# A change to a kernel

A Trainium2 kernel in raw Bass. Each change is traced through the code before it is run; then its result is given, and at the end why.

## The inputs

From the reference program:

~~~python
D_MODEL = 1024
BATCH = 1
SEQ = 128
DEPTH = 1
DEC_BATCH = 1
DEC_SEQ = 1024
PAST_LEN = 256
GRID_W = 64
CONV_W = D_MODEL // 2
DN_HEADS = 4
DK = 128
DV = 128
QK_W = DN_HEADS * DK
V_W = DN_HEADS * DV
D_MIX = CONV_W + V_W
D_FF = ((8 * D_MODEL // 3 + 127) // 128) * 128
CHUNK = 64
EPS = 1e-6
IN_COLS = 3 * CONV_W + 2 * QK_W + 2 * V_W + 4 * DN_HEADS
kernel_name = "hybrid_conv_gdn_diffusion_step"
_drawn_inputs = setup_inputs
def setup_inputs(seed: int = 0) -> dict:
    key = jax.random.key(seed)
    ks = jax.random.split(key, 24)
    nrm = lambda k, shape, s: jax.random.normal(k, shape, jnp.float32) * s
    dt = jnp.exp(jax.random.uniform(ks[10], (DEPTH, 2, DN_HEADS), jnp.float32,
                                    np.log(1e-3), np.log(1e-1)))
    return {
        "x_prompt": nrm(ks[0], (BATCH, SEQ, D_MODEL), 1.0),
        "x_sample": nrm(ks[1], (DEC_BATCH, DEC_SEQ, D_MODEL), 1.0),
        "state_deltanet": nrm(ks[2], (DEC_BATCH, DEPTH, 2, DN_HEADS, DK, DV), 0.3),
        "c": nrm(ks[3], (DEC_BATCH, D_MODEL), 1.0),
        "c_ctx": nrm(ks[4], (D_MODEL,), 1.0),
        "w_ada": nrm(ks[5], (DEPTH, D_MODEL, 6 * D_MODEL), 0.5 * D_MODEL ** -0.5),
        "b_ada": nrm(ks[6], (DEPTH, 6 * D_MODEL), 0.02),
        "norm1_w": 1.0 + nrm(ks[7], (DEPTH, D_MODEL), 0.02),
        "w_in": nrm(ks[8], (DEPTH, D_MODEL, IN_COLS), D_MODEL ** -0.5),
        "conv_a_w": nrm(ks[9], (DEPTH, 3, CONV_W), 0.5),
        "qkv_conv_w": nrm(ks[11], (DEPTH, 3, 2 * QK_W + V_W), 0.5),
        "a_log": jnp.log(jax.random.uniform(ks[12], (DEPTH, 2, DN_HEADS), jnp.float32, 1.0, 16.0)),
        "dt_bias": dt + jnp.log(-jnp.expm1(-dt)),
        "o_norm_w": 1.0 + nrm(ks[13], (DEPTH, DV), 0.02),
        "w_out": nrm(ks[14], (DEPTH, D_MIX, D_MODEL), D_MIX ** -0.5),
        "norm2_w": 1.0 + nrm(ks[15], (DEPTH, D_MODEL), 0.02),
        "w_up": nrm(ks[16], (DEPTH, D_MODEL, 2 * D_FF), D_MODEL ** -0.5),
        "ffn_conv_w": nrm(ks[17], (DEPTH, 3, 3, D_FF), 1.0 / 3.0),
        "w_down": nrm(ks[18], (DEPTH, D_FF, D_MODEL), D_FF ** -0.5),
        "final_norm_w": 1.0 + nrm(ks[19], (D_MODEL,), 0.02),
    }
def setup_inputs(seed=0):
    import zlib
    import numpy as np
    out = dict(_drawn_inputs(seed))
    spreads = {}
    factors = {'state_deltanet': 2.838, 'o_norm_w': 22.394, 'norm2_w': 8.0, 'final_norm_w': 8.153}
    for name, (base, spread) in spreads.items():
        noise = np.random.default_rng([zlib.crc32(name.encode()), seed]).standard_normal(out[name].shape)
        drawn = base * np.exp(spread * noise) if base else spread * noise
        out[name] = __import__('jax').numpy.asarray(drawn.astype(out[name].dtype))
    for name, factor in factors.items():
        out[name] = (out[name] * factor).astype(out[name].dtype)
    return out
~~~

## The kernel

This version passes the check below. Parts that the changes do not touch are left out, as marked.

~~~python
import numpy as np
import concourse.bass as bass
from concourse import mybir
from concourse.alu_op_type import AluOpType as ALU
F32 = mybir.dt.float32
F32R = mybir.dt.float32r
I32 = mybir.dt.int32
ACT = mybir.ActivationFunctionType
P = 128
D = 1024
KT = D // P
LAT, CTX = 1024, 128
T = LAT + CTX
TW = 384
NT = T // TW
LO = 2 * TW
GRID = 64
ROWS = LAT // GRID
# ... lines 19 to 38 left out
N_Z = N_QKV + N_AB + N_CONV + N_GATE
N_OUT = 8
GROUPS = 5
RAW = 4
# ... lines 43 to 45 left out
U_OUT = N_Z
U_FFN = U_OUT + N_OUT
U_TAIL = U_FFN + 1 + 12 * GROUPS
N_SPLIT = U_TAIL + 5
B_FFN = U_FFN
B_TAIL = B_FFN + 1 + 16 * GROUPS
# ... lines 52 to 71 left out
class Tally:
# ... lines 73 to 78 left out
    def value(self, n=None):
        n = self.n if n is None else n
        return n if self.i is None else self.i * self.per + n
# ... lines 82 to 87 left out
def build(nc, const, preds, xT, s0, wts, y_out, s_out, yc_d, g_d):
    BLK = T * 4
    at = [16512]
    def place(name, shape, dt, off=None):
        n = 4
        for s in shape[1:]:
            n *= s
        if off is None:
            off = at[0]
            at[0] += (n + 31) // 32 * 32
        return nc.alloc_sbuf_tensor_at(name, shape, dt, offset=off)
# ... lines 99 to 106 left out
    raw = place("raw", [P, RAW, D], F32)
    wH = place("wH", [P, 2, D], F32R)
    wL = place("wL", [P, 2, D], F32R)
    R0 = at[0]
    def blk(n):
        return R0 + n * BLK
# ... lines 113 to 121 left out
    ZS, ZC = ROWS * (GRID + 2), CTX + 2
    zp = place("zp", [P, ZS + ZC], F32, blk(28))
# ... lines 124 to 128 left out
    araw = place("araw", [P, ARAW, D], F32, blk(24))
# ... lines 130 to 172 left out
    gbA = [place(f"gbA{k}", [P, 2 * H, CH], F32, o + k % 2 * 2 * H * CH * 4)
           for k, o in enumerate((blk(30) - 4 * H * CH * 4, ) * 2 + (spare, ) * 2)]
    assert blk(28) + (ZS + ZC) * 4 + 4 * H * CH * 4 <= blk(30)
# ... lines 176 to 203 left out
        dl[d]["rs"] = put(f"rs{d}", [P, H])
    TX = put("TX", [P, H, CH])
    qsq = ptmp[:].rearrange("p a (b n) -> p (a b) n", n=P)
    oTok = place("oTok", [P, TT_, H, P], F32, blk(28))
    ycA = place("ycA", [P, 4, T], F32R, blk(12))
    ycB = place("ycB", [P, 4, T], F32R, blk(24))
    oH = place("oH", [P, H, T], F32R, blk(0))
    oL = place("oL", [P, H, T], F32R, blk(4))
    pH = place("pH", [P, 4, T], F32R, blk(24))
    pL = place("pL", [P, 4, T], F32R, blk(28))
# ... lines 214 to 219 stand in the diff
    ss2 = place("ss2", [P, T], F32, blk(30))
    ss3 = place("ss3", [P, T], F32, blk(5))
    sq3 = place("sq3", [P, 2, T], F32, blk(0))
    rstd3 = place("rstd3", [P, T], F32, blk(2))
    sqr3 = place("sqr3", [P, KT, T - LO], F32, blk(8))
    ps = nc.alloc_psum_tensor("ps", [P, 8, 512], F32)
    def ada_bank(m):
        return 5 if m == 1 else 6
    def mat(name):
        k = C_MAT + MATS.index(name) * P
        return cst[:, k:k + P]
    def bank3(side, n):
        return ps[:, 3 * side + n, 0:TW]
# ... lines 233 to 236 left out
    names = ("cst_in mat_in x_in0 x_in1 x_in2 x_in3 s0_in0 s0_in1 st_out0 st_out1 bias_set z_init ffn_init oz "
             "wh_ready wl_ready ada_used modrow_ready modps_ready sc_zero mod_ready tok_ps tok_done tok_out0 tok_out1 ssk_done sc_ready sq_ready "
             "sq_used sq_last sqr_ready sqr_used blk_first res_first res_last y_sent st_done rstd_ready u_ready hH_ready hL_ready blk_done side_free0 side_free1 conv_step "
# ... lines 240 to 244 left out
    steps = ("r_mask q_decayed o_sq o_scaled gb_exp r_exp ke vnew tt_off tt_low o_ln o_rs o_add "
             "y_val tt_diag tx_diag z_copy state pt vb o_red o_sum o_final ks qs ty ds out trq q_sq q_sum qk fin zz tt21").split()
    s = {n: nc.alloc_semaphore(n) for n in names + steps + [f"{n}_{d}" for n in loaded for d in range(2)]}
    raw_in = [nc.alloc_semaphore(f"raw_in{k}") for k in range(RAW)]
    ada_in = [nc.alloc_semaphore(f"ada_in{k}") for k in range(ARAW)]
    side_free = [s["side_free0"], s["side_free1"]]
    def units(eng, lo, hi, body):
        n = (hi - lo) // 4
        if n > 1:
            with eng.Fori(0, n) as i:
                for u in range(4):
                    body(i * 4 + (lo + u), lo + u, i)
        else:
            n = 0
        for w in range(lo + 4 * n, hi):
            body(w, w, 0)
    def landed(w4, i):
        return (i + (w4 // RAW + 1)) * 16
# ... lines 263 to 286 left out
    FIRST, REST = ((0, LO, 0),), ((LO, LAT, 0), (LAT, T, 1))
    END_SIDE = (B_TAIL + 3 + 6) % 2
# ... lines 289 to 302 left out
    with nc.Block() as block:
        @block.sync
        def _(sp):
            sp.dma_start(cst[:, 0:C_MAT], const[:, 0:C_MAT]).then_inc(s["cst_in"], 16)
            def load(w, w4, i):
                u = w - N_ADA if isinstance(w, int) else len(ORDER)
                src = N_ADA + ORDER[u] if u < len(ORDER) else w
                sp.dma_start(raw[:, w4 % RAW, :], wts[src]).then_inc(raw_in[w4 % RAW], 16)
# ... lines 311 to 325 left out
            def after_split(w, w4, i):
                sp.wait_ge(s["wl_ready"], w - RAW - N_ADA + 1)
# ... lines 328 to 343 left out
            for w in range(RAW):
                load(N_ADA + w, w, 0)
            for g in range(8):
                for a in range(16 + 4 * g, 20 + 4 * g):
                    ada_load(a)
                after_split(N_ADA + RAW + g, RAW + g, 0)
            ahead = N_ADA + U_OUT + 2 + RAW
            for v in range(RAW + 8, U_OUT + 2 + RAW):
# ... lines 352 to 369 left out
                for t in {20: (4,), 21: (5, 6), 22: (7,), 23: (8,)}.get(v, ()):
                    sp.wait_ge(s["level_done"], t - 3)
                    level_load(t)
                for t in {20: (2,), 21: (3, 4), 22: (5, 6), 23: (7,), 24: (8,), 25: (9, 10)}.get(v, ()):
# ... lines 374 to 380 left out
            sp.wait_ge(side_free[(N_Z - 1) % 2], (N_Z - 1) // 2 + 1)
# ... lines 382 to 428 left out
            for d in range(2):
                seen(sp, "tt_diag", d, TT_)
                seen(sp, "ks", d, LAST)
# ... lines 432 to 441 left out
            units(sp, ahead, N_UNITS, after_split)
            for b in range(KT):
                sp.wait_ge(s["y_ready"], b + 1)
                sp.dma_start(y_out[:, b, 0:LO], X[:, b, 0:LO]).then_inc(s["y_sent"], 16)
            for b in range(0, KT, 2):
                sp.wait_ge(s["y_ready"], KT + b + 1)
                sp.dma_start(y_out[:, b, LO:T], X[:, b, LO:T]).then_inc(s["y_sent"], 16)
# ... lines 449 to 486 left out
        def delta_act(act):
            A = nc.scalar.activation
            def first_out(d, x):
                seen(act, "out", d, x + 1)
                done(A(oTok[:, tile_of(d, x)], heads(bank_of(d)[2]), ACT.Copy), "o_add")
# ... lines 492 to 500 left out
            def key_end(d, y):
# ... lines 502 to 505 left out
                for h in range(H):
                    last = A(b["ke"][y % 2][:, h, :], b["kv"][:, h, :], ACT.Copy,
                             scale=SC[:, t, d, KE + h:KE + h + 1])
                done(last, "ke")
            def new_values(d, x):
                seen(act, "ty", d, x + 1)
                done(A(dl[d]["Y"][:], heads(bank_of(d)[0]), ACT.Copy, scale=(-1.0 if x < LAST else 1.0)), "vnew")
            for x in range(-1, TT_):
# ... lines 514 to 528 left out
                if y < TT_:
# ... lines 530 to 532 left out
                    for d in range(2):
# ... lines 534 to 536 left out
                        for c in range(2):
                            r = slice(CH * c + Q * d, CH * c + Q * d + Q)
                            f = slice(CH * c + Q - Q * d, CH * c + 2 * Q - Q * d)
                            A(b["TT"][y % 2][r, :, f], ps[r, 1, o:o + P].rearrange("p (h n) -> p h n", h=H), ACT.Copy,
# ... lines 541 to 543 left out
                        done(A(TX[r, :, f], ps[r, 1, o:o + P].rearrange("p (h n) -> p h n", h=H), ACT.Copy, scale=-1.0),
# ... lines 545 to 560 left out
                if x == LAST:
                    seen(act, "out", 1, TT_)
                    done(A(oTok[:, LAST], heads(bank_of(0)[2]), ACT.Copy), "o_add")
                if y < TT_:
                    for d in range(2):
# ... lines 566 to 568 left out
                        done(A(dl[d]["TT"][y % 2][own, :, other], src, ACT.Copy, scale=-1.0), "tt_low")
            log_mean(0, 4)
            root(0, 4)
        def delta_dve(dve):
            V = nc.vector
            def wanted(d, x):
                b, t = dl[d], tile_of(d, x)
                seen(dve, "ks", d, x + 1)
                seen(dve, "vb", d, x + 1)
                for h in range(H):
                    last = V.scalar_tensor_tensor(b["Y"][:, h, :], heads(bank_of(d)[0])[:, h, :],
                                                  SC[:, t, d, BG + h:BG + h + 1], b["vb"][:, h, :], ALU.mult, ALU.subtract)
# ... lines 581 to 692 left out
        def delta_pe(pe):
# ... lines 694 to 698 left out
            def by_head(k, left, right, start=True, stop=True):
                for h in range(H):
                    last = M(ps[:, k, h * P:h * P + P], left(h), right(h), start=(start if start is not None else h == 0),
                             stop=(stop if stop is not None else h == H - 1))
                return last
            def with_state(d, x):
# ... lines 705 to 708 left out
                done(by_head(bank_of(d)[0], lambda h: QKV[:, H + h, t * P:t * P + P], lambda h: b["S"][:, h, :]), "ks")
# ... lines 710 to 834 left out
                    third_products(y)
                if scan:
                    within(0, x)
                if pre:
                    query_rows(y)
                if scan:
                    within(1, x)
                if pre:
                    fourth_products(y)
        @block.gpsimd
# ... lines 845 to 852 stand in the diff
            def level_sum(t):
                r = gbA[t % 4]
                pool.wait_ge(s[f"level_in{t % 4}"], 32 * (t // 4 + 1))
                nc.gpsimd.tensor_tensor(r[:], r[:], per_head(cst[:, C_BELOW:C_BELOW + CH], 2 * H),
                                        ALU.add).then_inc(s["level_mask"], 1)
                pool.wait_ge(s["level_mask"], 2 * t + 1)
                pool.wait_ge(s["sc_tab"], 1)
                nc.gpsimd.tensor_tensor(r[:], r[:], along(la[:, t, :], CH), ALU.add).then_inc(s["level_mask"], 1)
                pool.wait_ge(s[f"low_in{t % 2}"], 16 * (t // 2 + 1))
                pool.wait_ge(s["level_mask"], 2 * t + 2)
# ... lines 863 to 865 left out
            for j in range(4):
                for k in range(3):
                    w = U_CONV + 3 * j + k
                    low(w + 2, w + 2)
                    if k == 2:
                        pool.wait_ge(s["yc_high"], j + 1)
                        nc.gpsimd.tensor_tensor(ycL[:], ccb[:], ycH[:].bitcast(F32), ALU.subtract).then_inc(s["yc_low"], 1)
                    for t in LEVEL_TILES.get(w + 2, ()):
                        level_sum(t)
            for g in range(N_GATE):
                w = U_GATE + g
                low(w + 2, w + 2)
                if g < N_GATE - 1:
# ... lines 879 to 885 stand in the diff
                                        ALU.subtract).then_inc(s["pL_ready"], 1)
            low(U_FFN + 2, U_FFN + 2)
            with pool.Fori(0, GROUPS) as g:
                u0 = U_FFN + 1
                for f in range(4):
                    low(g * 12 + (u0 + 2 * f + 2), u0 + 2 * f + 2)
                    low(g * 12 + (u0 + 2 * f + 3), u0 + 2 * f + 3)
                    if f < 3:
                        p_low(f, f, g * 4 + (f + 1))
                for j in range(4):
                    low(g * 12 + (u0 + 8 + j + 2), u0 + 8 + j + 2)
            for u in range(U_TAIL + 2, N_SPLIT - 1):
                low(u, u)
            p_low(0, 0, 4 * GROUPS + 1)
            low(N_SPLIT - 1, N_SPLIT - 1)
        @block.scalar
        def _(act):
# ... lines 903 to 906 left out
            for k, col in enumerate((C_C, C_CC)):
                last = A(scT[:, :, k], cst[:, col:col + KT], ACT.Tanh, scale=0.5)
            last.then_inc(s["act_step"], 1)
            def ada_rows(m):
# ... lines 911 to 913 left out
                A(modrow[:, m % 2, :], ps[:, ada_bank(m), :], ACT.Copy).then_inc(s["modrow_ready"], 1)
            astep = Tally(s["act_step"])
            astep.n = 1
            def square(k, b, sqb, total):
                if k == 0:
                    act.wait_ge(s[f"x_in{b // 2}"], 16)
                else:
                    xb = (U_OUT, B_TAIL + 3)[k - 1] + b
                    act.wait_ge(side_free[xb % 2], xb // 2 + 1)
                if b >= 3:
                    act.wait_ge(s["sq_used"], 6 * k + b - 2)
                if b < KT - 1:
                    A(sqb[:, b % 2, :] if b else total[:], X[:, b, :], ACT.Square).then_inc(s["sq_ready"], 1)
                else:
                    for n in range(NT):
                        c = slice(n * TW, n * TW + TW)
                        A(sqb[:, b % 2, c], X[:, b, c], ACT.Square).then_inc(s["sq_last"], 1)
            def norm_rstd(k, rs, side):
                for n in range(NT):
                    act.wait_ge(s["st_done"], NT * k + n + 1)
                    last = A(rs[:, n * TW:n * TW + TW], bank3(side, n), ACT.Ln, scale=1.0 / D, bias=biases[:, 0:1])
# ... lines 935 to 937 left out
            def square_first(k, b, sqb, total):
                if k == 1:
                    act.wait_ge(s["res_first"], b - 5)
                else:
                    xb = B_TAIL + 3 + b
                    act.wait_ge(side_free[xb % 2], xb // 2 + 1)
                if b >= 3:
                    act.wait_ge(s["sq_used"], 6 * k + b - 2)
                if b < KT - 1:
                    A(sqb[:, b % 2, 0:LO] if b else total[:, 0:LO], X[:, b, 0:LO], ACT.Square).then_inc(s["sq_ready"], 1)
                else:
                    for n in range(2):
                        c = slice(n * TW, n * TW + TW)
                        A(sqb[:, b % 2, c], X[:, b, c], ACT.Square).then_inc(s["sq_last"], 1)
            def square_rest(k, b, dst):
                if k == 1:
                    act.wait_ge(side_free[(U_OUT + b) % 2], (U_OUT + b) // 2 + 1)
                else:
                    act.wait_ge(s["res_last"], b + 1)
                last = k == 1 and b == KT - 1
                A(dst, X[:, b, LO:T], ACT.Square).then_inc(s["sq_last" if last else "sqr_ready"], 1)
            def ln_early(col):
                A(biases[:, col:col + 1], biases[:, 2:3], ACT.Ln)
            def log_part(k, rs, side, ns):
                for n in ns:
                    act.wait_ge(s["st_done"], NT * k + n + 1)
                    last = A(rs[:, n * TW:n * TW + TW], bank3(side, n), ACT.Ln, scale=1.0 / D, bias=biases[:, 0:1])
                astep.inc(last)
            def root_part(rs, ns):
                act.wait_ge(s["act_step"], astep.value())
                c = slice(ns[0] * TW, (ns[-1] + 1) * TW)
                A(rs[:, c], rs[:, c], ACT.Exp, scale=-0.5).then_inc(s["rstd_ready"], 1)
            def high_part(b, base, cols):
                act.wait_ge(s["u_ready"], base + b + 1)
                for lo, hi, which in cols:
                    last = A(hH[b][:, lo:hi], ub2[:, b % 2, lo:hi], ACT.Identity, bias=mod[:, 24 + b, which:which + 1])
                last.then_inc(s["hH_ready"], 1)
# ... lines 975 to 978 left out
                    A(hH[b][:, 0:LAT], ubuf[:, b % 2, 0:LAT], ACT.Identity, bias=mod[:, shift * 8 + b, 0:1])
                    A(hH[b][:, LAT:T], ubuf[:, b % 2, LAT:T], ACT.Identity,
                      bias=mod[:, shift * 8 + b, 1:2]).then_inc(s["hH_ready"], 1)
            for b in range(4):
                square(0, b, sq, ss)
            ada_rows(0)
            for b in range(4, KT):
                square(0, b, sq, ss)
            norm_rstd(0, rstd, 0)
# ... lines 988 to 994 stand in the diff
            def evac_rows(side, dst_s, dst_c, row):
                per = TW // GRID
                for n in range(NT):
                    rows = min(per, ROWS - n * per)
                    A(dst_s[:, row + n * per:row + n * per + rows, 1:GRID + 1],
                      bank3(side, n)[:, 0:rows * GRID].rearrange("p (r c) -> p r c", c=GRID), ACT.Copy)
                return A(dst_c[:, 1:CTX + 1], bank3(side, NT - 1)[:, LAT - (NT - 1) * TW:TW], ACT.Copy)
            zs = zp[:, 0:ZS].rearrange("p (r c) -> p r c", c=GRID + 2)
            zc = zp[:, ZS:ZS + ZC]
            act.wait_ge(s["z_init"], 1)
            def token_major(n):
# ... lines 1006 to 1011 left out
                copied = A(stage[n % 2][:], heads(6), ACT.Copy)
# ... lines 1013 to 1020 left out
            def tokens(b, lo, hi):
                for n in TOKENS.get(b + 1, ())[lo:hi]:
                    token_major(n)
            def qkv_block(b):
                act.wait_ge(s["blk_done"], b + 1)
                high(b + 2, b + 2, 0)
                if b == U_AB:
                    for n in range(NT):
                        last = A(abT[:, n * TW:n * TW + TW], bank3(b % 2, n)[0:16], ACT.Copy)
                    last.then_inc(side_free[b % 2], 1)
# ... lines 1031 to 1034 left out
                evac_rows(b % 2, zs, zc, 0).then_inc(side_free[b % 2], 1)
# ... lines 1036 to 1056 left out
            def table_sums():
# ... lines 1058 to 1060 left out
                A(GT[:, 1, :], ps[:, 7, 0:72], ACT.Copy)
                A(gB[:].rearrange("p t c -> p (t c)"), ps[:, 7, 72:144], ACT.Copy)
# ... lines 1063 to 1073 left out
            def table_rows():
                act.wait_ge(s["g_pe"], 2)
                A(grow[:].rearrange("p k n -> p (k n)"), ps[0:TT_ * 8, 7, 0:2 * P], ACT.Copy).then_inc(s["g_act"], 1)
# ... lines 1077 to 1090 left out
            for j in range(4):
                for k in range(3):
                    b = U_CONV + 3 * j + k
                    act.wait_ge(s["blk_done"], b + 1)
                    high(b + 2, b + 2, 0)
                    if k == 0:
                        if j:
                            act.wait_ge(s["yc_out1"], 16 * j)
                        for n in range(NT):
                            last = A(ccb[:, n * TW:n * TW + TW], bank3(b % 2, n), ACT.Copy)
                        last.then_inc(side_free[b % 2], 1)
                    for t in LEVEL_TILES.get(b + 1, ()):
                        level_exp(t)
                    tokens(b, 0, 4)
                    if k == 2:
                        act.wait_ge(side_free[b % 2], b // 2 + 1)
# ... lines 1107 to 1109 left out
                        A(ycH[:], ccb[:], ACT.Copy).then_inc(s["yc_high"], 1)
            for g in range(N_GATE):
                b = U_GATE + g
                act.wait_ge(s["blk_done"], b + 1)
                high(b + 2, b + 2, 0)
# ... lines 1115 to 1117 left out
                if g:
                    act.wait_ge(side_free[(b - 1) % 2], (b - 1) // 2 + 1)
                for n in range(NT):
                    last = A(tb[:, n * TW:n * TW + TW], bank3(b % 2, n), ACT.Tanh, scale=0.5)
                last.then_inc(s["tanh_done"], 1)
            act.wait_ge(side_free[(N_Z - 1) % 2], (N_Z - 1) // 2 + 1)
            act.dma_start(g_d[:, N_GATE - 1, :], acc[:]).then_inc(s["gate_last"], 16)
            act.wait_ge(s["gate_last"], 16)
            delta_act(act)
            seen(act, "o_final", 0, 5)
            seen(act, "o_final", 1, 4)
            for h in range(H):
                A(oH[:, h, :].rearrange("p (t n) -> p t n", n=P), oTok[:, :, h, :], ACT.Copy).then_inc(s["mixH"], 1)
            for b in range(U_OUT, U_FFN):
# ... lines 1132 to 1155 stand in the diff
            gs = G[:, 0:GS].rearrange("p (r c) -> p r c", c=GRID + 2)
            gc = G[:, GS:GS + ZC]
            act.wait_ge(s["ffn_init"], 1)
            def gt_block(f, side):
                if not isinstance(f, int) or f:
                    act.wait_ge(s["fc_done"], f)
                evac_rows(side, gs, gc, 1).then_inc(side_free[side], 1)
            def gelu(f, f4):
                act.wait_ge(s["fc_done"], f + 1)
                A(fa[:, f4 % 2, :], fa[:, f4 % 2, :], ACT.Gelu_apprx_tanh).then_inc(s["gelu_done"], 1)
            def p_high(f, f4, slot, side, nfree):
                act.wait_ge(side_free[side], nfree)
                A(pH[:, slot, :], fa[:, f4 % 2, :], ACT.Copy).then_inc(s["pH_ready"], 1)
            act.wait_ge(s["blk_done"], B_FFN + 1)
            high(U_FFN + 2, U_FFN + 2, 0)
            gt_block(0, B_FFN % 2)
            with act.Fori(0, GROUPS) as g:
                ub0, b0 = U_FFN + 1, B_FFN + 1
                for f in range(4):
                    act.wait_ge(s["blk_done"], g * 16 + (b0 + 2 * f + 1))
                    high(g * 12 + (ub0 + 2 * f + 2), ub0 + 2 * f + 2, g * 3)
# ... lines 1177 to 1179 left out
                    high(g * 12 + (ub0 + 2 * f + 3), ub0 + 2 * f + 3, g * 3)
                    p_high(g * 4 + f, f, f, (b0 + 2 * f + 1) % 2, g * 8 + ((b0 + 2 * f + 1) // 2 + 1))
                for j in range(4):
                    act.wait_ge(s["blk_done"], g * 16 + (b0 + 8 + 2 * j + 2))
                    high(g * 12 + (ub0 + 8 + j + 2), ub0 + 8 + j + 2, g * 3)
            f0 = 4 * GROUPS
            act.wait_ge(s["blk_done"], B_TAIL + 1)
            high(U_TAIL + 2, U_TAIL + 2, 0)
            gelu(f0, f0)
            gt_block(f0 + 1, B_TAIL % 2)
            act.wait_ge(s["blk_done"], B_TAIL + 2)
            high(U_TAIL + 3, U_TAIL + 3, 0)
            p_high(f0, f0, 0, (B_TAIL + 1) % 2, (B_TAIL + 1) // 2 + 1)
            gelu(f0 + 1, f0 + 1)
# ... lines 1194 to 1202 stand in the diff
                square_rest(2, b, sqr3[:, b, :])
                if b == 3:
                    ln_early(7)
            log_part(2, rstd3, END_SIDE, (2,))
            root_part(rstd3, (2,))
            for b in range(1, KT, 2):
                act.wait_ge(s["y_ready"], KT + b + 1)
                act.dma_start(y_out[:, b, LO:T], X[:, b, LO:T]).then_inc(s["y_sent"], 16)
        @block.vector
        def _(dve):
# ... lines 1213 to 1222 left out
            for k, col in enumerate((C_C, C_CC)):
# ... lines 1224 to 1238 left out
            def norm_apply(k, scl, ubuf, rs, shift):
                dve.wait_ge(s["rstd_ready"], k + 1)
                def u_of(b):
                    if b >= 2:
                        dve.wait_ge(s["hL_ready"], 8 * k + b - 1)
                    for which, (lo, hi) in enumerate(((0, LAT), (LAT, T))):
# ... lines 1245 to 1248 left out
                for b in range(KT):
# ... lines 1250 to 1253 left out
                    for which, (lo, hi) in enumerate(((0, LAT), (LAT, T))):
                        last = V.scalar_tensor_tensor(hL[b][:, lo:hi], ubuf[:, b % 2, lo:hi],
                                                      mod[:, shift * 8 + b, which:which + 1],
                                                      hH[b][:, lo:hi].bitcast(F32), ALU.add, ALU.subtract)
                    last.then_inc(s["hL_ready"], 1)
            def add_square(k, b, sqb, total):
# ... lines 1260 to 1262 left out
                V.tensor_tensor(total[:], total[:], sqb[:, b % 2, :], ALU.add).then_inc(s["sq_used"], 1)
# ... lines 1264 to 1269 left out
            dve.wait_ge(s["hL_ready"], 8)
            V.memset(zp[:], 0.0).then_inc(s["z_init"], 1)
            zs = zp[:, 0:ZS].rearrange("p (r c) -> p r c", c=GRID + 2)
            zc = zp[:, ZS:ZS + ZC]
# ... lines 1274 to 1285 left out
            def qkv_block(b, chain):
                o, p = ORDER[b], (b if b < U_AB else b - 1)
                dve.wait_ge(side_free[b % 2], b // 2 + 1)
# ... lines 1289 to 1299 left out
            def table_alpha():
# ... lines 1301 to 1312 left out
                V.scalar_tensor_tensor(gL[:], ab[:, :, 0:8], 0.0, gL[:], ALU.min, ALU.subtract)
# ... lines 1314 to 1318 left out
            def table_fields():
                dve.wait_ge(s["g_act"], 5)
                rows4 = lambda k: GT[:, k, :].rearrange("p (t d h) -> p t d h", d=2, h=H)
                for d in range(2):
                    V.scalar_tensor_tensor(field(NG)[:, :, d], lnk[:], -0.5, rows4(1)[:, :, d], ALU.mult, ALU.subtract)
# ... lines 1324 to 1332 left out
            for b in range(U_CONV):
# ... lines 1334 to 1344 left out
                for n in TOKENS.get(b + 1, ()):
# ... lines 1346 to 1392 left out
            def eliminate(gs, j):
# ... lines 1394 to 1399 left out
                for g in gs:
                    dve.wait_ge(lane[g].sem, lane[g].value())
                    lane[g].inc(V.tensor_tensor(held[g][:, 0:k, k:Q], held[g][:, 0:k, k:Q], tmp(g), ALU.subtract))
# ... lines 1403 to 1411 left out
            def solve_lanes(b):
# ... lines 1413 to 1415 left out
                for c in range(*columns.get(b, (0, 0))):
# ... lines 1417 to 1419 left out
            for j in range(4):
                b = U_CONV + 3 * j
                dve.wait_ge(s["qkv_done"], N_QKV)
                for t in LEVEL_TILES.get(b + 1, ()):
                    level(t)
                solve_lanes(b)
                dve.wait_ge(side_free[b % 2], b // 2 + 1)
# ... lines 1427 to 1429 left out
                per = TW // GRID
                for n in range(NT):
                    rows = min(per, ROWS - n * per)
                    V.tensor_tensor(zs[:, n * per:n * per + rows, 1:GRID + 1],
                                    bank3(b % 2, n)[:, 0:rows * GRID].rearrange("p (r c) -> p r c", c=GRID),
                                    ccb[:, n * TW:n * TW + rows * GRID].rearrange("p (r c) -> p r c", c=GRID), ALU.mult)
                V.tensor_tensor(zc[:, 1:CTX + 1], bank3(b % 2, NT - 1)[:, TW - CTX:TW], ccb[:, LAT:T],
                                ALU.mult).then_inc(side_free[b % 2], 1)
                dve.wait_ge(side_free[b % 2], b // 2 + 1)
                dve.wait_ge(s["qkv_done"], N_QKV)
                if j:
                    dve.wait_ge(side_free[(b - 2) % 2], (b - 2) // 2 + 1)
                for t in LEVEL_TILES.get(b + 1, ()):
# ... lines 1443 to 1448 left out
                for n in range(NT):
                    last = V.tensor_tensor(ccb[:, n * TW:n * TW + TW], bank3(b % 2, n), acc[:, n * TW:n * TW + TW],
                                           ALU.mult)
                last.then_inc(side_free[b % 2], 1)
                for t in LEVEL_TILES.get(b + 1, ()):
                    level(t)
                solve_lanes(b)
            for g in range(N_GATE):
# ... lines 1457 to 1460 left out
                else:
                    dve.wait_ge(side_free[(b - 1) % 2], (b - 1) // 2 + 1)
                for n in range(NT):
                    last = V.scalar_tensor_tensor(acc[:, n * TW:n * TW + TW], tb[:, n * TW:n * TW + TW], 1.0,
                                                  bank3(b % 2, n), ALU.add, ALU.mult)
                last.then_inc(side_free[b % 2], 1)
                solve_lanes(b)
            delta_dve(dve)
            for h in range(H):
                dve.wait_ge(s["mixH"], h + 1)
                V.tensor_tensor(oL[:, h, :].rearrange("p (t n) -> p t n", n=P), oTok[:, :, h, :],
                                oH[:, h, :].bitcast(F32).rearrange("p (t n) -> p t n", n=P),
                                ALU.subtract).then_inc(s["mixL"], 1)
            def residual(b, side, ob, gate):
                xs = (lambda lo, hi: X[:, ob, lo:hi])
                for n in range(NT):
                    lo, hi = n * TW, min((n + 1) * TW, LAT)
                    last = V.scalar_tensor_tensor(xs(lo, hi), bank3(side, n)[:, 0:hi - lo], mod[:, gate * 8 + ob, 0:1],
                                                  xs(lo, hi), ALU.mult, ALU.add)
                last = V.scalar_tensor_tensor(xs(LAT, T), bank3(side, NT - 1)[:, TW - CTX:TW],
                                              mod[:, gate * 8 + ob, 1:2], xs(LAT, T), ALU.mult, ALU.add)
                last.then_inc(side_free[side], 1)
            def residual_first(side, ob, gate):
                for n in range(2):
                    c = slice(n * TW, n * TW + TW)
                    last = V.scalar_tensor_tensor(X[:, ob, c], bank3(side, n), mod[:, gate * 8 + ob, 0:1], X[:, ob, c],
                                                  ALU.mult, ALU.add)
                return last
            def residual_rest(bank, ob, gate):
                for lo, hi, which in REST:
                    last = V.scalar_tensor_tensor(X[:, ob, lo:hi], ps[:, bank, lo - LO:hi - LO],
                                                  mod[:, gate * 8 + ob, which:which + 1], X[:, ob, lo:hi], ALU.mult, ALU.add)
                return last
            def add_first(k, b, sqb, total):
# ... lines 1495 to 1497 left out
                V.tensor_tensor(total[:, 0:LO], total[:, 0:LO], sqb[:, b % 2, 0:LO], ALU.add).then_inc(s["sq_used"], 1)
            def add_rest(src, total):
                dve.wait_ge(s["sqr_ready"], 1)
                V.tensor_tensor(total[:, LO:T], total[:, LO:T], src, ALU.add).then_inc(s["sqr_used"], 1)
            def scaled(b, base, cols):
                if b >= 2:
                    dve.wait_ge(s["hL_ready"], base + b - 1)
# ... lines 1505 to 1508 left out
            def low_part(b, base, cols):
                dve.wait_ge(s["hH_ready"], base + b + 1)
                dve.wait_ge(s["u_ready"], base + b + 1)
                for lo, hi, which in cols:
                    last = V.scalar_tensor_tensor(hL[b][:, lo:hi], ub2[:, b % 2, lo:hi], mod[:, 24 + b, which:which + 1],
                                                  hH[b][:, lo:hi].bitcast(F32), ALU.add, ALU.subtract)
                last.then_inc(s["hL_ready"], 1)
            for ob in range(KT - 2):
                b = U_OUT + ob
                dve.wait_ge(s[f"x2_in{ob // 2}"], 16)
                if ob > 1:
                    add_square(1, ob - 1, sq2, ss2)
                dve.wait_ge(s["blk_done"], b + 1)
                residual(b, b % 2, ob, 2)
            for d in range(2):
                dve.wait_ge(s[f"st_out{d}"], 16)
            V.memset(G[:], 0.0).then_inc(s["ffn_init"], 1)
            add_square(1, KT - 3, sq2, ss2)
            dve.wait_ge(s[f"x2_in{KT // 2 - 1}"], 16)
            dve.wait_ge(s["blk_first"], 1)
            residual_first((U_FFN - 2) % 2, KT - 2, 2).then_inc(s["res_first"], 1)
            add_first(1, KT - 2, sq2, ss2)
            dve.wait_ge(s["blk_first"], 2)
# ... lines 1532 to 1546 stand in the diff
            for b in range(1, KT):
                if b + 1 < KT:
                    scaled(b + 1, 8, FIRST)
                low_part(b, 8, FIRST)
            dve.wait_ge(s["rstd_ready"], 3)
            scaled(0, 16, REST)
            for b in range(KT):
                if b + 1 < KT:
                    scaled(b + 1, 16, REST)
                low_part(b, 16, REST)
            gs = G[:, 0:GS].rearrange("p (r c) -> p r c", c=GRID + 2)
            gc = G[:, GS:GS + ZC]
            fch = Tally(s["dve_step"])
            def conv9(f, f4, side, nfree, beside=None):
                dve.wait_ge(side_free[side], nfree)
# ... lines 1562 to 1585 left out
            def product(f, f4, side, ndone):
                dve.wait_ge(s["gelu_done"], f + 1)
                dve.wait_ge(s["blk_done"], ndone)
                for n in range(NT):
                    last = V.tensor_tensor(fa[:, f4 % 2, n * TW:n * TW + TW], fa[:, f4 % 2, n * TW:n * TW + TW],
                                           bank3(side, n), ALU.mult)
                last.then_inc(side_free[side], 1)
            def p_low(f4, slot, nhigh):
                dve.wait_ge(s["pH_ready"], nhigh)
                V.tensor_tensor(pL[:, slot, :], fa[:, f4 % 2, :], pH[:, slot, :].bitcast(F32),
                                ALU.subtract).then_inc(s["pL_last"], 1)
# ... lines 1597 to 1625 left out
            for ob in range(KT):
                b = B_TAIL + 3 + ob
                if ob == KT - 1:
                    add_first(2, KT - 2, sq3, ss3)
                dve.wait_ge(s["blk_first"], 2 + ob + 1)
                residual_first(b % 2, ob, 5).then_inc(side_free[b % 2], 1)
                if 1 < ob < KT - 1:
                    add_first(2, ob - 1, sq3, ss3)
            def last_third(ob):
                dve.wait_ge(s["blk_done"], B_TAIL + 3 + ob + 1)
                residual_rest((2, 6, 7)[ob % 3], ob, 5).then_inc(s["res_last"], 1)
# ... lines 1637 to 1642 left out
            for b in range(KT):
                final(b, 0, LO)
# ... lines 1645 to 1648 left out
            for b in range(KT):
                final(b, LO, T)
        @block.tensor
        def _(pe):
# ... lines 1653 to 1670 left out
            def stats(k, total, last_sq, side):
                pe.wait_ge(s["sq_used"], 6 * k + 6)
                for n in range(NT):
                    M(bank3(side, n), mat("ones"), total[:, n * TW:n * TW + TW], start=True, stop=False)
                for n in range(NT):
                    pe.wait_ge(s["sq_last"], NT * k + n + 1)
                    M(bank3(side, n), mat("ones"), last_sq[:, n * TW:n * TW + TW], start=False,
                      stop=True).then_inc(s["st_done"], 1)
            pe.wait_ge(s["sc_ready"], 2)
            for a in range(14):
                ada_unit(a)
            turn(0)
            pe.wait_ge(s["mat_in"], 16)
            stats(0, ss, sq[:, 1, :], 0)
            for a in range(14, 2 * KT):
# ... lines 1686 to 1701 stand in the diff
                    lhs = left(w, k)
                    for n in ns:
                        c = slice(n * TW, n * TW + TW)
                        out = bank3(side, n) if bank is None else ps[:, bank, 0:TW]
                        last = M(out, lhs, rh[:, c], start=(k == 0 and not lo), stop=(lo and k == kts - 1))
                        if not lo:
                            M(out, lhs, rl[:, c], start=False, stop=False)
                return last
            def product_block(side, kts, left, right, ready):
                for k in range(kts):
                    ready(k)
                    last = product_step(side, k, kts, left, right)
                last.then_inc(s["blk_done"], 1)
# ... lines 1715 to 1721 stand in the diff
                    pe.wait_ge(side_free[free[0]], free[1])
                product_block(free[0], KT, w_of(u4), of or h_of, ready)
            def model_pair(u, b, ready, of=None):
                for k in range(KT):
                    ready(k)
                    for o in range(2):
                        if k == 0:
                            pe.wait_ge(s["wl_ready"], u + o + 1)
                            if b + o >= 2:
                                pe.wait_ge(side_free[(b + o) % 2], (b + o) // 2)
# ... lines 1732 to 1738 left out
            def first_pair(k):
                pe.wait_ge(s["hL_ready"], k + 1)
# ... lines 1741 to 1762 left out
            def table_turn():
                pe.wait_ge(side_free[U_AB % 2], U_AB // 2 + 1)
# ... lines 1765 to 1769 left out
            def table_sums():
                pe.wait_ge(s["g_dve"], 4)
                for d in range(2):
                    for k, m in enumerate((("UI", "LS"), ("LI", "US"))[d]):
# ... lines 1774 to 1794 left out
            def beside(u, k):
                for n, slot in zip(TOKENS.get(u, ()), TOKEN_SLOT.get(len(TOKENS.get(u, ())), ())):
# ... lines 1797 to 1804 left out
                for n, t in enumerate(LEVEL_TILES.get(u, ())):
# ... lines 1806 to 1809 left out
            for b in (N_Z - 2, N_Z - 1):
                pe.wait_ge(side_free[b % 2], b // 2 + 1)
# ... lines 1812 to 1841 left out
            model_pair(U_OUT, U_OUT, mix_ready, mix_of)
            for u in range(U_OUT + 2, U_FFN - 2):
                model_block(u, u, (u % 2, u // 2), no_wait, mix_of)
            def first_tokens(u, b, k, of):
                if k == 0:
                    pe.wait_ge(s["wl_ready"], u + 1)
                    pe.wait_ge(side_free[b % 2], b // 2)
                return product_step(b % 2, k, KT, w_of(u), of, (0, 1))
            for u in (U_FFN - 2, U_FFN - 1):
                for k in range(KT):
                    last = first_tokens(u, u, k, mix_of)
                last.then_inc(s["blk_first"], 1)
            for u in (U_FFN - 2, U_FFN - 1):
                for k in range(KT):
                    last = product_step(u % 2, k, KT, w_of(u), mix_of, (2,))
# ... lines 1857 to 1869 stand in the diff
                    last = product_step((B_FFN + o) % 2, k, KT, w_of(U_FFN + o), h_of, (2,))
                last.then_inc(s["blk_done"], 1)
            def p_of(k):
                return pH[:, k, :], pL[:, k, :]
            def down(u, u4, b, bdyn, fis, width, nlow, nlast, first):
                left = lambda o: lambda w, k: w[:, u4 % 2, (k * width + o) * P:(k * width + o) * P + P]
                pe.wait_ge(s["wl_ready"], u + 1)
                if first:
                    pe.wait_ge(s["pL_ready"], nlow)
                    for o in range(2):
                        pe.wait_ge(side_free[(b + o) % 2], bdyn + (b + o) // 2)
# ... lines 1881 to 1885 left out
                for o in range(2 if first else 0, width):
                    pe.wait_ge(side_free[(b + o) % 2], bdyn + (b + o) // 2)
                    product_block((b + o) % 2, fis, left(o), p_of, no_wait)
            with pe.Fori(0, GROUPS) as g:
                for k in range(1, 8):
                    u, b = U_FFN + 1 + k, B_FFN + 1 + k
                    model_block(g * 12 + u, u, (b % 2, g * 8 + b // 2), no_wait)
                for j in range(4):
                    u, b = U_FFN + 9 + j, B_FFN + 9 + 2 * j
                    down(g * 12 + u, u, b, g * 8, 4, 2, g * 3 + 3, g + 1, j == 0)
                u, b = U_FFN + 13, B_FFN + 17
# ... lines 1897 to 1902 left out
            pe.wait_ge(s["wl_ready"], u + 1)
            pe.wait_ge(s["pL_ready"], 3 * GROUPS + 1)
            for ob in range(2):
                pe.wait_ge(side_free[(b + ob) % 2], (b + ob) // 2)
                product_step((b + ob) % 2, 0, 2, last_left(ob), p_of, (0, 1))
            pe.wait_ge(s["pL_last"], GROUPS + 1)
            for ob in range(KT):
                if ob == 4:
                    pe.wait_ge(s["wl_ready"], u + 2)
                if ob > 1:
                    pe.wait_ge(side_free[(b + ob) % 2], (b + ob) // 2)
                    product_step((b + ob) % 2, 0, 2, last_left(ob), p_of, (0, 1))
                product_step((b + ob) % 2, 1, 2, last_left(ob), p_of, (0, 1)).then_inc(s["blk_first"], 1)
            def rest_sum(ob):
                pe.wait_ge(s["sqr_ready"], 1 + ob + 1)
                return M(bank3(END_SIDE, 2), mat("ones"), sqr3[:, ob, :], start=(ob == 0), stop=(ob == KT - 1))
            for ob in range(KT):
                if ob >= 3:
                    pe.wait_ge(s["res_last"], ob - 2)
# ... lines 1922 to 1929 stand in the diff
                last = rest_sum(ob)
            last.then_inc(s["st_done"], 1)
def kernel(x_prompt, x_sample, state_deltanet, c, c_ctx, w_ada, b_ada, norm1_w, w_in, conv_a_w, qkv_conv_w,
           a_log, dt_bias, o_norm_w, w_out, norm2_w, w_up, ffn_conv_w, w_down, final_norm_w):
    import concourse.bacc as bacc
    from concourse.bass_utils import run_bass_kernel_spmd
    f = lambda a: np.asarray(a, dtype=np.float32)
    cols = lambda a: f(a).reshape(-1, P).T
    mats, preds, ind = constants()
    rep = lambda a: np.broadcast_to(f(a).reshape(1, -1), (P, 2 * H))
# ... lines 1940 to 1950 left out
    cw = D // 2
    us = [wa[k * P:k * P + P, m * D:m * D + D] for m in range(6) for k in range(KT)]
    blk = lambda lo: unit(wi[:, lo:lo + P])
# ... lines 1954 to 1977 left out
    args = [nc.dram_tensor(k, v.shape, dts.get(k, F32), kind="ExternalInput").ap() for k, v in ins.items()]
# ... lines 1979 to 1984 left out
    yt = r["y"].transpose(1, 0, 2).reshape(D, T).T
    return (np.ascontiguousarray(yt[LAT:])[None], np.ascontiguousarray(yt[:LAT])[None],
            np.ascontiguousarray(r["st"].transpose(1, 2, 0, 3))[None, None])
~~~

## The check

Each version is built for the chip and then run in the instruction-level simulator with its race detector on. The run must end, and the outputs must be finite and agree with the reference within bounds. A version can fail by a data race, a semaphore race, a deadlock, NaN or inf, wrong values, a read of memory that it has not written, or a refusal by the build. The simulator fills memory that was never written with NaN and refuses most reads of bytes that still belong to an earlier tile. The race detector takes semaphore waits and drains, with what follows from them, as order. Queue order serves between TensorE's matmuls and transposes, except in the row-tile case below; on another engine it does not order a compute instruction's write after an earlier compute instruction's read, whatever the distance. It also counts as data races, when nothing orders them, two engines on one PSUM bank and 32-partition quadrant, reads included; two matmuls from different row tiles of one tiling mode into one bank and quadrant; and two Pool instructions in which different Q7 cores both read or both write the same 16 partitions, the cores being counted from each operand's start partition. A wait on an engine's compute instruction covers its earlier compute instructions. Most reads of SBUF or PSUM bytes last written under another tensor's name are refused, padding included.

## Change 1, to the kernel above

~~~diff
--- before.py
+++ after.py
@@ -214,6 +214,13 @@
     GS = (ROWS + 2) * (GRID + 2)
     G = place("G", [P, GS + ZC], F32, blk(32))
     fa = place("fa", [P, 2, T], F32, blk(32) + ((GS + ZC) * 4 + 31) // 32 * 32)
+    fa_at = blk(32) + ((GS + ZC) * 4 + 31) // 32 * 32
+    w_late = [[place(f"w{x}_late{o}", [P, D], F32R, (229344 - 2 * BLK, fa_at)[o] + k * D * 4) for o in range(2)]
+              for k, x in enumerate("HL")]
+    def weight(k, u4):
+        if U_FFN - 2 <= u4 < U_FFN:
+            return w_late[k][u4 - U_FFN + 2][:, :]
+        return (wH, wL)[k][:, u4 % 2, :]
     sq2 = place("sq2", [P, 2, T], F32, blk(28))
     rstd2 = place("rstd2", [P, T], F32, blk(31))
     ub2 = place("ub2", [P, 2, T], F32, 229344 - 2 * BLK)
@@ -845,8 +852,8 @@
         def _(pool):
             def low(u, u4):
                 pool.wait_ge(s["wh_ready"], u + 1)
-                nc.gpsimd.tensor_tensor(wL[:, u4 % 2, :], raw[:, u4 % RAW, :],
-                                        wH[:, u4 % 2, :].bitcast(F32), ALU.subtract).then_inc(s["wl_ready"], 1)
+                nc.gpsimd.tensor_tensor(weight(1, u4), raw[:, u4 % RAW, :],
+                                        weight(0, u4).bitcast(F32), ALU.subtract).then_inc(s["wl_ready"], 1)
             low(0, 0)
             low(1, 1)
             units(pool, 2, U_CONV + 2, lambda u, u4, i: low(u, u4))
@@ -879,7 +886,8 @@
                     pool.wait_ge(side_free[w % 2], w // 2 + 1)
                     pool.dma_start(g_d[:, g, :], acc[:]).then_inc(s["gate_out"], 16)
             delta_pool(pool)
-            units(pool, U_OUT + 2, U_FFN + 2, lambda u, u4, i: low(u, u4))
+            for u in range(U_OUT + 2, U_FFN + 2):
+                low(u, u)
             def p_low(f, slot, cnt):
                 pool.wait_ge(s["pH_ready"], cnt)
                 nc.gpsimd.tensor_tensor(pL[:, slot, :], fa[:, f % 2, :], pH[:, slot, :].bitcast(F32),
@@ -988,7 +996,7 @@
             ada_rows(1)
             def high(u, u4, i):
                 act.wait_ge(raw_in[u4 % RAW], landed(u4, i))
-                A(wH[:, u4 % 2, :], raw[:, u4 % RAW, :], ACT.Copy).then_inc(s["wh_ready"], 1)
+                A(weight(0, u4), raw[:, u4 % RAW, :], ACT.Copy).then_inc(s["wh_ready"], 1)
             high(0, 0, 0)
             high(1, 1, 0)
             norm_high(0, ub, 0)
@@ -1132,24 +1140,24 @@
                 if b < U_FFN - 2:
                     act.wait_ge(s["blk_done"], b + 1)
                     high(b + 2, b + 2, 0)
+                if U_FFN - 4 <= b < U_FFN - 2:
+                    high(b + 4, b + 4, 0)
+                if b < U_FFN - 2:
                     square(1, b - U_OUT, sq2, ss2)
             square_first(1, KT - 2, sq2, ss2)
             ln_early(4)
             square_first(1, KT - 1, sq2, ss2)
             log_part(1, rstd2, 1, (0, 1))
             root_part(rstd2, (0, 1))
+            high_part(0, 8, FIRST)
             square_rest(1, KT - 2, sq2[:, 0, LO:T])
             ln_early(5)
-            for b in range(2):
-                high_part(b, 8, FIRST)
+            high_part(1, 8, FIRST)
+            square_rest(1, KT - 1, sq2[:, 1, LO:T])
             act.wait_ge(s["blk_done"], U_FFN)
-            high(U_FFN + 1, U_FFN + 1, 0)
-            square_rest(1, KT - 1, sq2[:, 1, LO:T])
-            high_part(2, 8, FIRST)
             log_part(1, rstd2, 1, (2,))
-            high_part(3, 8, FIRST)
             root_part(rstd2, (2,))
-            for b in range(4, KT):
+            for b in range(2, KT):
                 high_part(b, 8, FIRST)
             for b in range(KT):
                 high_part(b, 16, REST)
@@ -1194,9 +1202,10 @@
             act.wait_ge(s["blk_done"], B_TAIL + 3)
             high(U_TAIL + 4, U_TAIL + 4, 0)
             p_high(f0 + 1, f0 + 1, 1, (B_TAIL + 2) % 2, (B_TAIL + 2) // 2 + 1)
-            for b in range(KT):
+            for b in range(KT - 1):
                 square_first(2, b, sq3, ss3)
             ln_early(6)
+            square_first(2, KT - 1, sq3, ss3)
             log_part(2, rstd3, END_SIDE, (0, 1))
             root_part(rstd3, (0, 1))
             for b in range(KT):
@@ -1532,15 +1541,13 @@
             residual_first((U_FFN - 1) % 2, KT - 1, 2).then_inc(s["res_first"], 1)
             b = U_FFN - 2
             dve.wait_ge(s["blk_done"], b + 1)
-            dve.wait_ge(raw_in[U_FFN % RAW], landed(U_FFN, 0))
-            V.tensor_copy(wH[:, U_FFN % 2, :], raw[:, U_FFN % RAW, :]).then_inc(s["wh_ready"], 1)
-            residual_rest(3 * (b % 2) + 2, KT - 2, 2).then_inc(side_free[b % 2], 1)
-            add_rest(sq2[:, 0, LO:T], ss2)
             dve.wait_ge(s["rstd_ready"], 2)
             dve.wait_ge(s["res_first"], 2)
             scaled(0, 8, FIRST)
+            residual_rest(3 * (b % 2) + 2, KT - 2, 2).then_inc(side_free[b % 2], 1)
             scaled(1, 8, FIRST)
             low_part(0, 8, FIRST)
+            add_rest(sq2[:, 0, LO:T], ss2)
             b += 1
             dve.wait_ge(s["blk_done"], b + 1)
             residual_rest(3 * (b % 2) + 2, KT - 1, 2).then_inc(side_free[b % 2], 1)
@@ -1686,16 +1693,20 @@
                 ada_unit(a)
             turn(1)
             pe.wait_ge(s["mod_ready"], 2)
-            def stats_part(k, total, last_sq, side, ns):
+            def stats_total(k, total, side, ns):
                 if 0 in ns:
                     pe.wait_ge(s["sq_used"], 6 * k + 6)
                 else:
-                    pe.wait_ge(s["sqr_used"], 1 if k == 1 else KT - 1)
+                    pe.wait_ge(s["sqr_used"], 1)
                 for n in ns:
                     M(bank3(side, n), mat("ones"), total[:, n * TW:n * TW + TW], start=True, stop=False)
+            def stats_last(k, last_sq, side, ns):
                 for n in ns:
                     pe.wait_ge(s["sq_last"], NT * k + n + 1)
                     M(bank3(side, n), mat("ones"), last_sq(n), start=False, stop=True).then_inc(s["st_done"], 1)
+            def stats_part(k, total, last_sq, side, ns):
+                stats_total(k, total, side, ns)
+                stats_last(k, last_sq, side, ns)
             def product_step(side, k, kts, left, right, ns=range(NT), bank=None):
                 rh, rl = right(k)
                 for w, lo in ((wH, False), (wL, True)):
@@ -1715,7 +1726,7 @@
             def h_of(k):
                 return hH[k], hL[k]
             def w_of(u4):
-                return lambda w, k: w[:, u4 % 2, k * P:k * P + P]
+                return lambda w, k: weight(int(w is wL), u4)[:, k * P:k * P + P]
             def model_block(u, u4, free, ready, of=None):
                 pe.wait_ge(s["wl_ready"], u + 1)
                 if free[1] is not None:
@@ -1857,13 +1868,12 @@
                     if u == U_FFN - 2 and k == 3:
                         stats_part(1, ss2, lambda n: sq2[:, 1, n * TW:n * TW + TW], 1, (0, 1))
                 last.then_inc(s["blk_done"], 1)
-            for o, ks in ((0, (0, 1, 2)), (1, (0, 1, 2)), (0, (3,)), (1, (3,)), (0, (4,)), (1, (4,)), (0, (5,)), (1, (5,)),
-                          (0, (6,)), (1, (6,)), (0, (7,)), (1, (7,))):
-                for k in ks:
-                    pe.wait_ge(s["hL_ready"], 9 + k)
+            for k in range(KT):
+                pe.wait_ge(s["hL_ready"], 9 + k)
+                for o in range(2):
                     first_tokens(U_FFN + o, B_FFN + o, k, h_of)
-                if (o, ks) == (1, (0, 1, 2)):
-                    stats_part(1, ss2, lambda n: sq2[:, 1, n * TW:n * TW + TW], 1, (2,))
+                    if (k, o) == (0, 0):
+                        stats_part(1, ss2, lambda n: sq2[:, 1, n * TW:n * TW + TW], 1, (2,))
             for o in range(2):
                 for k in range(KT):
                     pe.wait_ge(s["hL_ready"], 17 + k)
@@ -1922,8 +1932,10 @@
                 for k in range(2):
                     last = product_step(0, k, 2, last_left(ob), p_of, (2,), (2, 6, 7)[ob % 3])
                 last.then_inc(s["blk_done"], 1)
+                if ob == 0:
+                    stats_total(2, ss3, END_SIDE, (0, 1))
                 if ob == 1:
-                    stats_part(2, ss3, lambda n: sq3[:, 1, n * TW:n * TW + TW], END_SIDE, (0, 1))
+                    stats_last(2, lambda n: sq3[:, 1, n * TW:n * TW + TW], END_SIDE, (0, 1))
                 if ob >= 4:
                     rest_sum(ob - 4)
             for ob in range(4, KT):
~~~

### Trace

1. Hunks in order.
 - Layout: adds `w_late` (four [P, 1024] F32R tensors) over the bytes of `ub2` and `fa`, and a selector `weight(k, u4)` for units U_FFN-2 and U_FFN-1.
 - Pool `low`: operands now come from `weight`; it uses `wh_ready` and `wl_ready`.
 - Pool loop: `units(...)` for U_OUT+2..U_FFN+1 is unrolled in Python.
 - ACT `high`: destination is `weight(0, u4)`.
 - ACT out-projection loop: adds `high(b + 4, b + 4, 0)`; drops the later `high(U_FFN + 1, ...)`; reorders `high_part` and `square_rest`.
 - ACT tail: `ln_early(6)` moves before the last `square_first`.
 - DVE: drops its copy of unit U_FFN into `wH` with its `wh_ready` increment; moves `scaled(0)` and `add_rest`.
 - PE: splits `stats_part`; `w_of` uses `weight`; FFN first-token order is interleaved; the final statistics are spread over ob 0 and 1.

2. Space and indices. BLK = 1152*4 = 4608. `w_late0` starts at 229344-9216; H takes 4096 bytes and L the next 4096, 8192 of 9216. `w_late1` at `fa_at` lies inside `fa`'s 9216 bytes in the same way. `G` ends at or before `fa_at`, so its memset misses `w_late1`. The unit index must be a Python int for the comparison; `low(u, u)` in the unrolled loop gives that, and Fori callers pass an int `u4`. In `product_step`, `w` is `wH` or `wL`, so `int(w is wL)` selects correctly. This closes.

3. Which units does ACT split, and in what order? The lines are `high(b + 2, b + 2, 0)` under `b < U_FFN - 2`, then `if U_FFN - 4 <= b < U_FFN - 2: high(b + 4, b + 4, 0)`. N_OUT = 8, so b runs U_FFN-8..U_FFN-1.
 - b = U_FFN-8: unit U_FFN-6.
 - b = U_FFN-5: unit U_FFN-3.
 - b = U_FFN-4: unit U_FFN-2, then unit U_FFN.
 - b = U_FFN-3: unit U_FFN-1, then unit U_FFN+1.
 - later b: none.
 Each unit is split once, so the total of `wh_ready` is kept without the DVE copy. The order is not ascending: U_FFN comes before U_FFN-1.

4. Does `wh_ready` still name the unit? Each `high` adds 1, and `low` waits `pool.wait_ge(s["wh_ready"], u + 1)`. After unit U_FFN-3 the value is U_FFN-2. At b = U_FFN-4, `high(U_FFN-2)` makes it U_FFN-1, and `high(U_FFN)` makes it U_FFN. Pool takes `for u in range(U_OUT + 2, U_FFN + 2): low(u, u)` in ascending order. `low(U_FFN-2)` waits for U_FFN-1, which is right. `low(U_FFN-1)` waits for U_FFN, and that value is reached by the split of unit U_FFN, not of unit U_FFN-1.

5. What does that early `low(U_FFN-1)` touch? It reads `weight(0, U_FFN-1)`, that is `w_late[0][1]` at `fa_at`, and writes `w_late[1][1]`. The only writer of `w_late[0][1]` is `high(U_FFN-1)` in the next trip of ACT's loop. Between the two, ACT runs `square(1, b - U_OUT, ...)`, which waits for the residual of that block, and then `act.wait_ge(s["blk_done"], b + 1)` at b = U_FFN-3, a whole further block of 72 matmuls. Does anything delay Pool? It finishes `low(U_FFN-2)` and then sees only the `wh_ready` wait; no wait for `raw_in` or `blk_done` stands in `low`. So Pool reads a tensor that no instruction has written yet.

6. What lies in those bytes? `w_late[0][1]` has no write anywhere before. The bytes were either never written or last written under some other tensor of the earlier phases; the earlier users of that region are left out. Both cases are refused at the read. Once ACT does write, it also forms an unordered pair with Pool's read, but that write comes later in time. PE's residue product would also use a wrong low part.

7. Is the slot reuse of the early FFN units sound otherwise? `high(U_FFN)` writes `wH[:, U_FFN % 2, :]`, last used by unit U_FFN-4, and ACT has waited `blk_done` U_FFN-3, which is that block. `high(U_FFN+1)` reuses the slot of U_FFN-3 after `blk_done` U_FFN-2. `raw` slots are recycled on `wl_ready`, and `high` waits `landed`. These hold.

8. Overwrite of `w_late0` by `ub2`: `scaled(0, 8, FIRST)` comes after `dve.wait_ge(s["blk_done"], b + 1)` with b = U_FFN-2, and that increment follows the rest-columns product of unit U_FFN-2, its last reader. `fa` is written later still, after DVE's wait on `blk_done` U_FFN. Closed. Whether ACT's early write to `w_late` meets the state DMA that `st_out0` and `st_out1` guard for `G` depends on layout lines left out.

9. Deadlock around rstd2: ACT gives `rstd_ready` 2; DVE then does `scaled(0)`, the residual and `scaled(1)`. ACT's `high_part(0)` frees DVE's `low_part(0)`; ACT's `square_rest(KT-2)` frees `add_rest`; DVE's next residual frees `square_rest(KT-1)`. PE's statistics at (k, o) = (0, 0) need `sqr_used` 1 and `sq_last`, and both follow from these. No cycle.

10. Final statistics: `stats_total(2, ...)` waits `sq_used` 18, given after `add_first(2, KT - 2)`, which DVE issues after the ob = 6 residual that reads END_SIDE's first banks. Starting at ob = 0 therefore does not overwrite an unread sum. `square_first(2, KT - 1)` after `ln_early(6)` changes no dependence.

11. Weighing: the swapped order of units U_FFN and U_FFN-1 against a counting semaphore is the one fault that closes against the code. Pool has microseconds of work against a full block on PE, so it reads `w_late[0][1]` before its first write. The refused read is met first; the unordered pair with ACT's later write (B) is its second face. The forecast is a read of unwritten or foreign bytes.

Verdict before the run: it reads memory that it has not written, or goes out of bounds (chance of passing: 4 in 100).

### Result

The version read memory that it had not written, or went out of bounds.

~~~text
RuntimeError: Attempt to read data for sbuf tensor wH_late1_172 (id: 129) accessed memory that's potentially conflicting with
  - gbL1_117 (line 98, 
~~~

## Trying a fix

Steps 4 to 6 found it. The message, cut after `gbL1_117`, refuses a read of `wH_late1_172`, step 5's `w_late[0][1]`, over bytes still under `gbL1`. The repair must split units in ascending order, both late units before U_FFN, so that each `wh_ready` count names its own unit.

~~~diff
--- before.py
+++ after.py
@@ -1140,7 +1140,6 @@
                 if b < U_FFN - 2:
                     act.wait_ge(s["blk_done"], b + 1)
-                    high(b + 2, b + 2, 0)
-                if U_FFN - 4 <= b < U_FFN - 2:
-                    high(b + 4, b + 4, 0)
+                    for u in {U_FFN - 4: (U_FFN - 2, U_FFN - 1), U_FFN - 3: (U_FFN, U_FFN + 1)}.get(b, (b + 2,)):
+                        high(u, u, 0)
                 if b < U_FFN - 2:
                     square(1, b - U_OUT, sq2, ss2)
~~~

ACT now splits every unit once and in ascending order, so `low(U_FFN - 1)` starts after its own high part. Units U_FFN and U_FFN+1 enter the `wH` slots only after `blk_done` reaches U_FFN-2, past both old readers. The `raw` loads they await depend on earlier low parts, so no cycle forms. The remaining risk is the write of `w_late` one block sooner over bytes of left-out tensors, perhaps against the state DMA. Chance of passing: 77 in 100.

The patched version passed the check.

The pass confirms that ascending splits cure the fault, with no race found, not even the one the forecast feared from writing `w_late[0][1]` a block sooner; it was not run on a chip. No wait is added. Given up is the early split of U_FFN, now one trip later; three splits at b = U_FFN-4 would also ascend, untried. The other hunks passed together, none proven alone.

## Why change 1 failed

The rule that decides is in the code: `wh_ready` is a bare count, so it tells Pool which unit is ready only if the increments come in unit order. Before the change ACT split `b + 2` in ascending trips, and DVE added the count of U_FFN only after `blk_first` 2, which PE gives after the low part of U_FFN-1.

A chip would be harmed (not run): the Trainium skill's architecture page says engines synchronize only through semaphores, so the low part would be `raw` minus stale bytes, and PE would multiply with it.

The trace in hindsight. Steps 3 to 5 decided it: the order U_FFN-2, U_FFN, U_FFN-1, U_FFN+1, the counts U_FFN-1 and U_FFN, and a block of 8*3*3 = 72 matmuls all recount correctly. Step 6 left open whether the bytes were never written or foreign; the message settles it as foreign. The unordered pair that step 6 adds is gone in the patched version, where the write precedes the increment that Pool waits for. Step 7 is wrong about `raw` in change 1: `low(U_FFN-1)` can run before ACT's `high(U_FFN-1)`, and the early `wl_ready` count U_FFN lets SP's wait for unit U_FFN+3 pass, whose load goes into the same slot, before ACT has read it. The patch closes this, because Pool's low part again follows ACT's read of that slot. The doubt in step 8 about the state DMA rests on left-out lines; the passing run raised no objection there.

To carry over. When a change moves one producer call ahead of others that raise the same counting semaphore, list the increments in issue order beside the consumer's units, and check that each awaited count cannot be reached before that unit's own increment.
